# A change to a kernel

A Trainium2 kernel in Tile. Each change is traced through the code before it is run; then its result is given, and at the end why.

## The inputs

From the reference program:

~~~python
D_MODEL = 2048
BATCH = 1
SEQ = 256
DEPTH = 1
CHUNK = 64
HEAD_DIM = 128
MIX_WIDTH = D_MODEL
N_HEADS_FOX = MIX_WIDTH // (2 * HEAD_DIM)
N_HEADS_SB = MIX_WIDTH // (2 * HEAD_DIM)
WIDTH_FOX = N_HEADS_FOX * HEAD_DIM
WIDTH_SB = N_HEADS_SB * HEAD_DIM
IN_COLS = 3 * WIDTH_FOX + N_HEADS_FOX + 3 * WIDTH_SB
D_FF = ((8 * D_MODEL // 3 + 255) // 256) * 256
CONV_WIDTH = 3
Q_BLOCK = 128
EPS = 1e-6
kernel_name = "fox_stickbreak_hybrid_convffn"
_drawn_inputs = setup_inputs
def setup_inputs(seed: int = 0) -> dict:
    key = jax.random.key(seed)
    ks = jax.random.split(key, 14)
    nrm = jax.random.normal
    f32 = jnp.float32
    return {
        "x": nrm(ks[0], (BATCH, SEQ, D_MODEL), f32),
        "attn_norm": 1.0 + 0.02 * nrm(ks[1], (DEPTH, D_MODEL), f32),
        "w_in": nrm(ks[2], (DEPTH, D_MODEL, IN_COLS), f32) * D_MODEL ** -0.5,
        "b_forget": 3.0 + 0.5 * nrm(ks[3], (DEPTH, N_HEADS_FOX), f32),
        "q_norm": 1.0 + 0.02 * nrm(ks[4], (DEPTH, HEAD_DIM), f32),
        "k_norm": 1.0 + 0.02 * nrm(ks[5], (DEPTH, HEAD_DIM), f32),
        "out_norm_fox": 1.0 + 0.02 * nrm(ks[6], (DEPTH, WIDTH_FOX), f32),
        "out_norm_sb": 1.0 + 0.02 * nrm(ks[7], (DEPTH, WIDTH_SB), f32),
        "w_out": nrm(ks[8], (DEPTH, MIX_WIDTH, D_MODEL), f32) * MIX_WIDTH ** -0.5,
        "ffn_norm": 1.0 + 0.02 * nrm(ks[9], (DEPTH, D_MODEL), f32),
        "w_up": nrm(ks[10], (DEPTH, D_MODEL, 2 * D_FF), f32) * D_MODEL ** -0.5,
        "conv_w": nrm(ks[11], (DEPTH, CONV_WIDTH, 2 * D_FF), f32) * CONV_WIDTH ** -0.5,
        "conv_b": 0.02 * nrm(ks[12], (DEPTH, 2 * D_FF), f32),
        "w_down": nrm(ks[13], (DEPTH, D_FF, D_MODEL), f32) * D_FF ** -0.5,
    }
def setup_inputs(seed=0):
    import zlib
    import numpy as np
    out = dict(_drawn_inputs(seed))
    spreads = {}
    factors = {'q_norm': 6.291,
     'k_norm': 5.396,
     'out_norm_fox': 5.074,
     'out_norm_sb': 5.313,
     'ffn_norm': 4.844,
     'conv_b': 5.169}
    for name, (base, spread) in spreads.items():
        noise = np.random.default_rng([zlib.crc32(name.encode()), seed]).standard_normal(out[name].shape)
        drawn = base * np.exp(spread * noise) if base else spread * noise
        out[name] = __import__('jax').numpy.asarray(drawn.astype(out[name].dtype))
    for name, factor in factors.items():
        out[name] = (out[name] * factor).astype(out[name].dtype)
    return out
~~~

## The kernel

This version passes the check below.

~~~python
from collections import deque
from contextlib import ExitStack
import concourse.bass as bass
import concourse.tile as tile
from concourse import mybir
from concourse._compat import with_exitstack
F32 = mybir.dt.float32
F32R = mybir.dt.float32r
AF = mybir.ActivationFunctionType
ALU = mybir.AluOpType
AX = mybir.AxisListType
P = 128
D = 2048
S = 256
NT = S // P
KT = D // P
HD = 128
NH = 8
WF = NH * HD
IN_COLS = 6 * WF + NH
DFF = 5632
NFT = DFF // P
EPS = 1e-6
BIG = -1.0e30
QSCALE = HD ** -0.5
C_ID, C_TRI, C_ONE = (P * i for i in range(3))
C_ROW = 3 * P
R_A, R_B, R_C, R_01, R_2, R_3, R_H = 0, 1, 2, 3, 4, 5, 6
C_MF = C_ROW + R_H + NH
C_MS, C_NTRI, C_NONE = (C_MF + P * i for i in range(1, 4))
C_COLS = C_MF + 4 * P
AHEAD = 200
WINDOW = 2
FFN_PARTS = [(0, 16), (16, 32), (32, 44)]
@with_exitstack
def hybrid_layer(
    ctx: ExitStack,
    tc: tile.TileContext,
    x: bass.AP,
    attn_norm: bass.AP,
    w_in: bass.AP,
    b_forget: bass.AP,
    q_norm: bass.AP,
    k_norm: bass.AP,
    out_norm_fox: bass.AP,
    out_norm_sb: bass.AP,
    w_out: bass.AP,
    ffn_norm: bass.AP,
    w_up: bass.AP,
    conv_w: bass.AP,
    conv_b: bass.AP,
    w_down: bass.AP,
    cst: bass.AP,
    out: bass.AP,
):
    nc = tc.nc
    act, dve = nc.scalar, nc.vector
    act.preload_act_table_set("natural_log_exp_and_others")
    xf = x.rearrange("b s d -> (b s) d")
    of = out.rearrange("b s d -> (b s) d")
    wi, wo, wu, wd = w_in[0], w_out[0], w_up[0], w_down[0]
    const = ctx.enter_context(tc.tile_pool(name="const", bufs=1))
    wpool = ctx.enter_context(tc.tile_pool(name="wpool", bufs=3))
    big = ctx.enter_context(tc.tile_pool(name="big", bufs=1))
    small = ctx.enter_context(tc.tile_pool(name="small", bufs=4))
    psa = ctx.enter_context(tc.tile_pool(name="psa", bufs=4, space=bass.MemoryType.PSUM))
    psb = ctx.enter_context(tc.tile_pool(name="psb", bufs=2, space=bass.MemoryType.PSUM))
    def f32(t):
        return t.bitcast(F32)
    NC2 = 2 * NFT
    cs = const.tile([P, C_MF], F32, name="cs")
    prow = const.tile([50, P], F32, name="prow")
    crow = const.tile([NC2, 4, P], F32, name="crow")
    bf = const.tile([P, NH], F32, name="bf")
    x2 = big.tile([P, NT, D], F32, name="x2")
    xt = [x2[:, t, :] for t in range(NT)]
    xp = xf.rearrange("(t p) d -> p t d", p=P)
    def load_x(k, n):
        nc.sync.dma_start(x2[:, :, k * P : (k + n) * P], xp[:, :, k * P : (k + n) * P])
    with tc.high_priority(offset=AHEAD):
        load_x(0, 2)
        nc.sync.dma_start(cs[:, :P], cst[:, :P])
        nc.sync.dma_start(prow[:KT, :], attn_norm[0].rearrange("(n p) -> n p", p=P))
    ident = cs[:, C_ID : C_ID + P]
    tri = cs[:, C_TRI : C_TRI + P]
    tri_one = cs[:, C_TRI : C_TRI + 2 * P]
    ones = cs[:, C_ONE : C_ONE + P]
    def row(i):
        return cs[:, C_ROW + i : C_ROW + i + 1]
    def load_parameters(masks):
        r0 = KT
        for src, n in (
            (ffn_norm, KT), (out_norm_fox, NH), (out_norm_sb, NH), (q_norm, 1), (k_norm, 1)
        ):
            nc.sync.dma_start(prow[r0 : r0 + n, :], src[0].rearrange("(n p) -> n p", p=P))
            r0 += n
        nc.sync.dma_start(cs[:, P:], cst[:, P:C_MF])
        nc.sync.dma_start(masks, cst[:, C_MF:])
        nc.sync.dma_start(bf, b_forget.to_broadcast([P, NH]))
        nc.sync.dma_start(crow[:, :3, :], conv_w[0].rearrange("w (n p) -> n w p", p=P))
        nc.sync.dma_start(crow[:, 3, :], conv_b[0].rearrange("(n p) -> n p", p=P))
    def rsqrt(out_, ss, scale, n):
        a = small.tile([P, n], F32, name="rs_a", tag=f"rs_a{n}")
        y = small.tile([P, n], F32, name="rs_y", tag=f"rs_y{n}")
        u = small.tile([P, n], F32, name="rs_u", tag=f"rs_u{n}")
        dve.tensor_scalar(a, ss, scale, EPS, op0=ALU.mult, op1=ALU.add)
        act.activation(y, a, AF.Ln)
        act.activation(y, y, AF.Exp, scale=-0.5)
        dve.tensor_tensor(u, a, y, op=ALU.mult)
        dve.tensor_tensor(u, u, y, op=ALU.mult)
        dve.tensor_scalar(u, u, -0.5, 1.5, op0=ALU.mult, op1=ALU.add)
        dve.tensor_tensor(out_, y, u, op=ALU.mult)
    pcol = const.tile([P, 50], F32, name="pcol")
    ga = const.tile([P, KT], F32, name="ga")
    g_ffn = pcol[:, KT : 2 * KT]
    g_fox, g_sb = pcol[:, 2 * KT : 2 * KT + NH], pcol[:, 2 * KT + NH : 2 * KT + 2 * NH]
    g_q, g_k = pcol[:, 48:49], pcol[:, 49:50]
    def columns(dst, rows, n):
        pp = psb.tile([P, 512], F32, name="pp", tag="t")
        nc.tensor.transpose(pp[:, :n], rows, ident[:n, :n])
        dve.tensor_copy(dst, pp[:, :n])
    hT = big.tile([P, KT, 2, S], F32R, name="hT")
    def transposed_split(k, g):
        ps = psb.tile([P, 2, S], F32, name="ps_x", tag="t")
        for j in range(2):
            for t in range(NT):
                nc.tensor.transpose(
                    ps[:, j, t * P : (t + 1) * P], xt[t][:, (k + j) * P : (k + j + 1) * P], ident
                )
        for j in range(2):
            i = k + j
            act.activation(hT[:, i, 0, :], ps[:, j, :], AF.Identity, scale=g[:, i : i + 1])
            dve.scalar_tensor_tensor(
                hT[:, i, 1, :], ps[:, j, :], g[:, i : i + 1], f32(hT[:, i, 0, :]),
                op0=ALU.mult, op1=ALU.subtract,
            )
    def sums_of_squares(ss, c):
        for t in range(NT):
            junk = tmp.tile([P, 512], F32, name="junk", tag="raw", bufs=4)
            act.activation(junk, xt[t][:, c * 512 : (c + 1) * 512], AF.Square, accum_out=ss[:, t, c : c + 1])
    def token_factors(ss, n):
        rstd = const.tile([P, NT], F32, name=f"rstd{n}")
        ssum = small.tile([P, NT], F32, name="ssum", tag="ssum")
        dve.tensor_reduce(ssum, ss, axis=AX.X, op=ALU.add)
        rsqrt(rstd, ssum, 1.0 / D, NT)
        dg = []
        for t in range(NT):
            dg.append(small.tile([P, P], F32, name="dg", tag="dg", bufs=2))
            dve.tensor_scalar(dg[t], ident, rstd[:, t : t + 1], None, op0=ALU.mult)
        return rstd, dg
    def in_every_partition(dg, n):
        R = const.tile([P, S], F32, name=f"R{n}")
        pr = psb.tile([P, S], F32, name="pr", tag="t")
        for t in range(NT):
            nc.tensor.matmul(pr[:, t * P : (t + 1) * P], ones, dg[t], start=t == 0, stop=t == NT - 1)
        dve.tensor_copy(R, pr)
        return R
    waiting = deque()
    def step():
        for g in list(waiting)[:WINDOW]:
            if next(g, g) is g:
                waiting.remove(g)
    def finish():
        while waiting:
            step()
    def weights(src, a, b):
        raw = wpool.tile([P, 2048], F32, name="w_raw", tag="w_raw")
        hi = wpool.tile([P, 2048], F32R, name="w_hi", tag="w_hi", bufs=2)
        lo = wpool.tile([P, 2048], F32R, name="w_lo", tag="w_lo", bufs=2)
        n = a * b
        r3 = raw[:, :n].rearrange("p (a b) -> p a b", a=a)
        with tc.high_priority(offset=AHEAD):
            nc.sync.dma_start(r3, src)
            act.copy(hi[:, :n], raw[:, :n])
            dve.tensor_tensor(lo[:, :n], raw[:, :n], f32(hi[:, :n]), op=ALU.subtract)
        return (
            hi[:, :n].rearrange("p (a b) -> p a b", a=a),
            lo[:, :n].rearrange("p (a b) -> p a b", a=a),
        )
    def rows_of(w, k0, n, c0, cols):
        return w[k0 * P : (k0 + n) * P, c0 : c0 + cols].rearrange("(k p) c -> p k c", p=P)
    def token_major(lhs, w, k0, nk, c0, cols, pieces=None, before=None):
        acc = [psa.tile([P, 512], F32, name=f"acc{t}", tag="acc") for t in range(NT)]
        k = 0
        for n in pieces or [4] * (nk // 4):
            if before:
                before(k, n)
            hi, lo = weights(rows_of(w, k0 + k, n, c0, cols), n, cols)
            for i in range(n):
                first, last = k + i == 0, k + i == nk - 1
                lh = lhs(k + i)
                for t in range(NT):
                    lhi = lh[:, 0, t * P : (t + 1) * P]
                    llo = lh[:, 1, t * P : (t + 1) * P]
                    o = acc[t][:, :cols]
                    nc.tensor.matmul(o, lhi, hi[:, i, :], start=first, stop=False)
                    nc.tensor.matmul(o, lhi, lo[:, i, :], start=False, stop=False)
                    nc.tensor.matmul(o, llo, hi[:, i, :], start=False, stop=last)
            k += n
            step()
        return acc
    n_acc = 0
    def feature_major(w, c0, spare):
        nonlocal n_acc
        pool, tag = (psa, "acc") if n_acc % 3 or not spare else (psb, "s")
        acc = pool.tile([P, 2, S], F32, name="pu", tag=tag)
        n_acc += 1
        for kh in range(2):
            hi, lo = weights(rows_of(w, 8 * kh, 8, c0, 2 * P), 8, 2 * P)
            for i in range(8):
                k = 8 * kh + i
                for j in range(2):
                    fs = slice(j * P, (j + 1) * P)
                    for n, (a, b) in enumerate(((hi, 0), (hi, 1), (lo, 0))):
                        nc.tensor.matmul(
                            acc[:, j, :], a[:, i, fs], hT[:, k, b, :],
                            start=k + j + n == 0, stop=k == KT - 1 and n == 2,
                            skip_group_check=True,
                        )
            step()
        return acc
    with ExitStack() as actx:
        at = actx.enter_context(tc.tile_pool(name="at", bufs=1))
        tmp = actx.enter_context(tc.tile_pool(name="tmp", bufs=2))
        def project(c0, cols, **kw):
            return token_major(lambda k: hT[:, k], wi, 0, KT, c0, cols, **kw)
        def scaled(dst, ps, t):
            act.activation(dst, ps, AF.Identity, scale=rstd1[:, t : t + 1])
        def to_heads(dst, rows, t, scale):
            ps = psb.tile([P, 4, P], F32, name="ps_h", tag="t")
            for h in range(4):
                nc.tensor.transpose(ps[:, h, :], rows[:, h * HD : (h + 1) * HD], ident)
            act.activation(dst[:, :, t * P : (t + 1) * P], ps, AF.Identity, scale=scale)
        def fox_rows(acc, dst, g):
            rows = []
            for t in range(NT):
                raw = tmp.tile([P, 512], F32, name="raw", tag="raw", bufs=4)
                scaled(raw, acc[t], t)
                rows.append(raw)
            for t in range(NT):
                raw = rows[t]
                r3 = raw.rearrange("p (h d) -> p h d", h=4)
                sq = tmp.tile([P, 512], F32, name="sq", tag="raw", bufs=4)
                dve.tensor_tensor(sq, raw, raw, op=ALU.mult)
                ss = small.tile([P, 4], F32, name="ss", tag="ss")
                dve.tensor_reduce(ss, sq.rearrange("p (h d) -> p h d", h=4), axis=AX.X, op=ALU.add)
                r = small.tile([P, 4], F32, name="r", tag="r")
                rsqrt(r, ss, 1.0 / HD, 4)
                dve.tensor_tensor(r3, r3, r.unsqueeze(2).to_broadcast([P, 4, HD]), op=ALU.mult)
            yield
            yield
            for t in range(NT):
                to_heads(dst, rows[t], t, g)
                yield
        oT = [at.tile([P, 2, S], F32R, name=f"oT{h}") for h in range(2 * NH - 4)]
        oT += [hT[:, KT - 4 + i] for i in range(4)]
        ssq = [at.tile([P, S], F32, name=f"ssq{i}") for i in range(2)]
        def attended(po, h, g, group):
            o = oT[group * NH + h]
            act.activation(o[:, 0, :], po, AF.Identity, scale=g[:, h : h + 1])
            dve.scalar_tensor_tensor(
                o[:, 1, :], po, g[:, h : h + 1], f32(o[:, 0, :]), op0=ALU.mult, op1=ALU.subtract
            )
            if h == 0:
                act.activation(ssq[group], po, AF.Square)
            else:
                sq = tmp.tile([P, S], F32, name="osq", tag="t1", bufs=3)
                act.activation(sq, po, AF.Square)
                dve.tensor_tensor(ssq[group], ssq[group], sq, op=ALU.add)
        def opening(k, n):
            if k % 4 and k > 2:
                return
            n = 2 if k < 4 else 4
            with tc.high_priority(offset=AHEAD):
                if k == 0:
                    columns(ga, prow[:KT, :], KT)
                else:
                    load_x(k, n)
                for j in range(k, k + n, 2):
                    transposed_split(j, ga)
        acc_q0 = project(0, 512, pieces=(2,) * 8, before=opening)
        masks = tmp.tile([P, 4 * P], F32, name="masks", tag="raw", bufs=4)
        load_parameters(masks)
        ss1 = const.tile([P, NT, 4], F32, name="ss1")
        for c in range(4):
            sums_of_squares(ss1, c)
        rstd1, dg1 = token_factors(ss1, 1)
        columns(pcol, prow, 50)
        identR = at.tile([P, P], F32R, name="identR")
        masksR = at.tile([P, 4 * P], F32R, name="masksR")
        dve.tensor_copy(identR, ident)
        dve.tensor_copy(masksR, masks)
        maskF, maskS, ntri = masksR[:, :P], masksR[:, P : 2 * P], masksR[:, 2 * P :]
        gq = const.tile([P, 1], F32, name="gq")
        dve.tensor_scalar(gq, g_q, QSCALE, None, op0=ALU.mult)
        def heads_tile(name):
            return at.tile([P, 4, S], F32, name=name, tag="qk", bufs=4)
        qT0 = heads_tile("qA0")
        waiting.append(fox_rows(acc_q0, qT0, gq))
        step()
        vA = at.tile([P, NT, WF], F32, name="vA")
        lf = at.tile([P, NT, NH], F32, name="lf")
        for j in range(3):
            acc = project(2 * WF + 344 * j, 344)
            n = 344 if j < 2 else 336
            for t in range(NT):
                scaled(vA[:, t, 344 * j : 344 * j + n], acc[t][:, :n], t)
                if j == 2:
                    dve.scalar_tensor_tensor(
                        lf[:, t, :], acc[t][:, 336:344], rstd1[:, t : t + 1], bf,
                        op0=ALU.mult, op1=ALU.add,
                    )
        chi = at.tile([P, S], F32R, name="chi")
        cL = at.tile([P, S], F32R, name="cL")
        cR = at.tile([P, S], F32, name="cR")
        def gates():
            la = tmp.tile([P, NT, NH], F32, name="la", tag="la")
            act.activation(la, lf, AF.Abs)
            act.activation(la, la, AF.Exp, scale=-1.0)
            act.activation(la, la, AF.Ln, bias=1.0)
            dve.scalar_tensor_tensor(lf, lf, 0.0, la, op0=ALU.min, op1=ALU.subtract)
            lrep = tmp.tile([P, NT, 16, NH], F32, name="lrep", tag="t1", bufs=3)
            for t in range(NT):
                dve.tensor_copy(lrep[:, t], lf[:, t, :].unsqueeze(1).to_broadcast([P, 16, NH]))
            yield
            pc = psb.tile([P, 512], F32, name="pc", tag="t")
            l0 = lrep[:, 0].rearrange("p a b -> p (a b)")
            l1 = lrep[:, 1].rearrange("p a b -> p (a b)")
            nc.tensor.matmul(pc[:, :S], l0, tri_one, start=True, stop=False)
            nc.tensor.matmul(pc[:, P:S], l1, tri, start=False, stop=True)
            clo = tmp.tile([P, S], F32, name="clo", tag="t1", bufs=3)
            act.copy(chi, pc[:, :S])
            dve.tensor_tensor(clo, pc[:, :S], f32(chi), op=ALU.subtract)
            ct = tmp.tile([P, S], F32, name="ct", tag="t1", bufs=3)
            dve.tensor_scalar(ct, clo, row(R_B), row(R_C), op0=ALU.mult, op1=ALU.add)
            dve.scalar_tensor_tensor(cL, f32(chi), row(R_A), ct, op0=ALU.mult, op1=ALU.add)
            ct2 = tmp.tile([P, S], F32, name="ct2", tag="t1", bufs=3)
            dve.tensor_scalar(ct2, clo, row(R_3), row(R_01), op0=ALU.mult, op1=ALU.add)
            dve.scalar_tensor_tensor(cR, f32(chi), row(R_2), ct2, op0=ALU.mult, op1=ALU.add)
        waiting.append(gates())
        step()
        def fox_head(h, qT, kT, first):
            while any(g in waiting for g in first):
                yield
            cRh = tmp.tile([P, S], F32R, name="cRh", tag="cRh")
            dve.tensor_scalar(cRh, cR, row(R_H + h), None, op0=ALU.mult)
            yield
            ps = psb.tile([P, 3, P], F32, name="ps_s", tag="s")
            q, k = qT[:, h % 4, :], kT[:, h % 4, :]
            s0, s1 = ps[:, 0, :], ps[:, 1:3, :].rearrange("p a b -> p (a b)")
            nc.tensor.matmul(s0, q[:, :P], k[:, :P], start=True, stop=False)
            nc.tensor.matmul(s1, q[:, P:], k, start=False, stop=False)
            nc.tensor.matmul(s0, identR, maskF, start=False, stop=False)
            nc.tensor.matmul(ps[:, 2, :], identR, maskF, start=False, stop=False)
            nc.tensor.matmul(s0, cL[:, :P], cRh[:, :P], start=False, stop=False)
            nc.tensor.matmul(s1, cL[:, P:], cRh, start=False, stop=True)
            nm = small.tile([P, NT], F32, name="nm", tag="nm")
            dve.tensor_reduce(nm[:, 0:1], s0, axis=AX.X, op=ALU.max, negate=True)
            dve.tensor_reduce(nm[:, 1:2], s1, axis=AX.X, op=ALU.max, negate=True)
            l = small.tile([P, NT], F32, name="l", tag="l")
            pr = tmp.tile([P, 3, P], F32, name="pr", tag="pr")
            p0, p1 = pr[:, 0, :], pr[:, 1:3, :].rearrange("p a b -> p (a b)")
            act.activation(p0, s0, AF.Exp, bias=nm[:, 0:1], accum_out=l[:, 0:1])
            act.activation(p1, s1, AF.Exp, bias=nm[:, 1:2], accum_out=l[:, 1:2])
            rl = small.tile([P, NT], F32, name="rl", tag="rl")
            dve.reciprocal(rl, l)
            dve.tensor_scalar(p0, p0, rl[:, 0:1], None, op0=ALU.mult)
            dve.tensor_scalar(p1, p1, rl[:, 1:2], None, op0=ALU.mult)
            yield
            yield
            pt = psb.tile([P, 3, P], F32, name="ps_p", tag="s")
            for i in range(3):
                nc.tensor.transpose(pt[:, i, :], pr[:, i, :], ident)
            pT = tmp.tile([P, 3, P], F32, name="pT", tag="pT")
            act.copy(pT, pt)
            yield
            po = psb.tile([P, S], F32, name="ps_o", tag="t")
            hs = slice(h * HD, (h + 1) * HD)
            nc.tensor.matmul(po, vA[:, 0, hs], pT[:, 0:2, :].rearrange("p a b -> p (a b)"), start=True, stop=False)
            nc.tensor.matmul(po[:, P:], vA[:, 1, hs], pT[:, 2, :], start=False, stop=True)
            attended(po, h, g_fox, 0)
        for half in range(2):
            if half:
                qT = heads_tile("qA1")
                waiting.append(fox_rows(project(512, 512), qT, gq))
                step()
            else:
                qT = qT0
            kT = heads_tile(f"kA{half}")
            waiting.append(fox_rows(project(WF + 512 * half, 512), kT, g_k))
            step()
            first = list(waiting)
            for h in range(4 * half, 4 * half + 4):
                waiting.append(fox_head(h, qT, kT, first))
        B0 = 3 * WF + NH
        R1 = in_every_partition(dg1, 1)
        R1q = const.tile([P, S], F32, name="R1q")
        dve.tensor_scalar(R1q, R1, QSCALE, None, op0=ALU.mult)
        def sb_heads(c0, scale, name):
            dst = heads_tile(name)
            for i in range(0, 4, 2):
                acc = feature_major(wi, c0 + i * P, False)
                dve.tensor_tensor(
                    dst[:, i : i + 2, :], acc, scale.unsqueeze(1).to_broadcast([P, 2, S]), op=ALU.mult
                )
            return dst
        def sb_head(h, qT, kT, v):
            q, k = qT[:, h % 4, :], kT[:, h % 4, :]
            ps = psb.tile([P, 3, P], F32, name="ps_z", tag="s")
            z0, z1 = ps[:, 0:2, :].rearrange("p a b -> p (a b)"), ps[:, 2, :]
            zz = ps.rearrange("p a b -> p (a b)")
            mm = nc.tensor.matmul
            mm(z0, k[:, :P], q, start=True, stop=False)
            mm(z1, k[:, P:], q[:, P:], start=False, stop=False)
            mm(ps[:, 0, :], identR, maskS, start=False, stop=False)
            mm(z1, identR, maskS, start=False, stop=True)
            e = tmp.tile([P, 3 * P], F32, name="e", tag="pr")
            act.activation(e, zz, AF.Abs)
            act.activation(e, e, AF.Exp, scale=-1.0)
            act.activation(e, e, AF.Ln, bias=1.0)
            sp = tmp.tile([P, 3 * P], F32, name="sp", tag="sp", bufs=1)
            dve.scalar_tensor_tensor(sp, zz, 0.0, e, op0=ALU.max, op1=ALU.add)
            sps = tmp.tile([P, 2, 3 * P], F32R, name="sps", tag="sps")
            act.copy(sps[:, 0, :], sp)
            dve.tensor_tensor(sps[:, 1, :], sp, f32(sps[:, 0, :]), op=ALU.subtract)
            yield
            for i in range(2):
                s = sps[:, i, :]
                mm(z0, ntri[:, :P], s[:, : 2 * P], start=False, stop=False, skip_group_check=True)
                mm(ps[:, 1, :], ntri[:, P:], s[:, 2 * P :], start=False, stop=False, skip_group_check=True)
                mm(z1, ntri[:, :P], s[:, 2 * P :], start=False, stop=i == 1, skip_group_check=True)
            w = tmp.tile([P, 3, P], F32, name="w", tag="pT")
            act.activation(w, ps, AF.Exp)
            yield
            po = psb.tile([P, S], F32, name="ps_o", tag="t")
            hs = slice((h % 4) * HD, (h % 4 + 1) * HD)
            mm(po, v[:, 0, hs], w[:, 0:2, :].rearrange("p a b -> p (a b)"), start=True, stop=False)
            mm(po[:, P:], v[:, 1, hs], w[:, 2, :], start=False, stop=True)
            attended(po, h, g_sb, 1)
        for half in range(2):
            qT = sb_heads(B0 + 512 * half, R1q, f"qB{half}")
            kT = sb_heads(B0 + WF + 512 * half, R1, f"kB{half}")
            v = at.tile([P, NT, 512], F32, name=f"vB{half}", tag="vB", bufs=1)
            acc = project(B0 + 2 * WF + 512 * half, 512)
            for t in range(NT):
                scaled(v[:, t, :], acc[t], t)
            for h in range(4 * half, 4 * half + 4):
                waiting.append(sb_head(h, qT, kT, v))
        ss2 = const.tile([P, NT, 4], F32, name="ss2")
        def next_rows(c):
            for k in range(4 * c, 4 * c + 4, 2):
                transposed_split(k, g_ffn)
            yield
        for group in range(2):
            rg = const.tile([P, NT], F32, name=f"rg{group}")
            if group == 1:
                finish()
            for c in range(4):
                acc = token_major(lambda k: oT[group * NH + k], wo, group * NH, NH, 512 * c, 512)
                if c == 0:
                    pg = psb.tile([P, NT], F32, name="pg", tag="t")
                    for t in range(NT):
                        nc.tensor.matmul(
                            pg[:, t : t + 1], ssq[group][:, t * P : (t + 1) * P], ones[:, 0:1],
                            start=t == 0, stop=t == NT - 1,
                        )
                    rsqrt(rg, pg, 1.0 / WF, NT)
                for t in range(NT):
                    xs = xt[t][:, c * 512 : (c + 1) * 512]
                    dve.scalar_tensor_tensor(
                        xs, acc[t], rg[:, t : t + 1], xs, op0=ALU.mult, op1=ALU.add
                    )
                if group == 1:
                    sums_of_squares(ss2, c)
                    waiting.append(next_rows(c))
    rstd2, dg2 = token_factors(ss2, 2)
    ccol = const.tile([P, 4, NC2], F32, name="ccol")
    R = None
    def convolution_parameters():
        for i in range(4):
            pc = psb.tile([P, 512], F32, name="pcc", tag="t")
            nc.tensor.transpose(pc[:, :NC2], crow[:, i, :], ident[:NC2, :NC2])
            dve.tensor_copy(ccol[:, i, :], pc[:, :NC2])
    ff = ctx.enter_context(tc.tile_pool(name="ff", bufs=2))
    nu = 4
    up = [ff.tile([P, 2, 2 + S], F32, name=f"up{i}") for i in range(nu)]
    for u in up:
        dve.memset(u[:, :, 0:2], 0.0)
    n_up = 0
    def convolved(ps, f0):
        nonlocal n_up
        u = up[n_up % nu]
        n_up += 1
        dve.tensor_tensor(u[:, :, 2:], ps, R.unsqueeze(1).to_broadcast([P, 2, S]), op=ALU.mult)
        a = ff.tile([P, 2, S], F32, name="cv", tag="cv", bufs=4)
        for j in range(2):
            f = f0 + j
            act.activation(
                a[:, j, :], u[:, j, 2:], AF.Identity,
                scale=ccol[:, 2, f : f + 1], bias=ccol[:, 3, f : f + 1],
            )
            for w in range(2):
                dve.scalar_tensor_tensor(
                    a[:, j, :], u[:, j, w : w + S], ccol[:, w, f : f + 1], a[:, j, :],
                    op0=ALU.mult, op1=ALU.add,
                )
        return a
    def up_pair(f0):
        nonlocal R
        acc = feature_major(wu, f0 * P, True)
        if R is None:
            R = in_every_partition(dg2, 2)
            convolution_parameters()
        return convolved(acc, f0)
    gT = {}
    for n_part, (f_lo, f_hi) in enumerate(FFN_PARTS):
        for f in range(f_lo, f_hi, 2):
            gate = up_pair(f)
            val = up_pair(NFT + f)
            act.activation(gate, gate, AF.Silu)
            dve.tensor_tensor(gate, gate, val, op=ALU.mult)
            g2 = ff.tile([P, 2, 2, S], F32R, name="g2", tag="g2", bufs=12)
            act.copy(g2[:, 0], gate)
            dve.tensor_tensor(g2[:, 1], gate, f32(g2[:, 0]), op=ALU.subtract)
            for j in range(2):
                gT[f + j] = g2[:, :, j, :]
        for c in range(4):
            acc = token_major(lambda k: gT[f_lo + k], wd, f_lo, f_hi - f_lo, 512 * c, 512)
            for t in range(NT):
                xs = xt[t][:, c * 512 : (c + 1) * 512]
                dve.tensor_tensor(xs, acc[t], xs, op=ALU.add)
                if n_part == len(FFN_PARTS) - 1:
                    nc.sync.dma_start(of[t * P : (t + 1) * P, c * 512 : (c + 1) * 512], xs)
def _constants():
    import numpy as np
    c = np.zeros((P, C_COLS), np.float32)
    i, j = np.arange(P)[:, None], np.arange(P)[None, :]
    c[:, C_ID : C_ID + P] = i == j
    c[:, C_TRI : C_TRI + P] = i <= j
    c[:, C_ONE : C_ONE + P] = 1.0
    c[:, C_NTRI : C_NTRI + P] = np.where(i >= j, -1.0, 0.0)
    c[:, C_NONE : C_NONE + P] = -1.0
    c[:, C_MF : C_MF + P] = np.where(j > i, BIG, 0.0)
    c[:, C_MS : C_MS + P] = np.where(i >= j, BIG, 0.0)
    p = np.arange(P)
    r = c[:, C_ROW:C_MF]
    r[:, R_A] = p < 8
    r[:, R_B] = (p >= 8) & (p < 16)
    r[:, R_C] = (p >= 16) & (p < 32)
    r[:, R_01] = p < 16
    r[:, R_2] = np.where((p >= 16) & (p < 24), -1.0, 0.0)
    r[:, R_3] = np.where((p >= 24) & (p < 32), -1.0, 0.0)
    for h in range(NH):
        r[:, R_H + h] = (p % NH == h) & (p < 32)
    return c
_INS = [
    "x", "attn_norm", "w_in", "b_forget", "q_norm", "k_norm", "out_norm_fox", "out_norm_sb",
    "w_out", "ffn_norm", "w_up", "conv_w", "conv_b", "w_down",
]
_OUTS = [((1, S, D), "float32")]
def kernel(**inputs):
    import numpy as _np
    import concourse.bacc as _bacc
    import concourse.tile as _tile
    from concourse import mybir as _mybir
    from concourse.bass_utils import run_bass_kernel_spmd as _run
    nc = _bacc.Bacc("TRN2", target_bir_lowering=False, num_devices=1)
    given = {name: _np.ascontiguousarray(inputs[name]) for name in _INS}
    given["cst"] = _constants()
    arrays, args = {}, []
    for name, a in given.items():
        arrays[f"in_{name}_dram"] = a
        args.append(nc.dram_tensor(f"in_{name}_dram", a.shape, _mybir.dt.from_np(a.dtype), kind="ExternalInput").ap())
    for i, (shape, dtype) in enumerate(_OUTS):
        dt = _mybir.dt.from_np(_np.dtype(dtype))
        args.append(nc.dram_tensor(f"out_{i}_dram", shape, dt, kind="ExternalOutput").ap())
    with _tile.TileContext(nc) as tc:
        hybrid_layer(tc, *args)
    r = _run(nc, [arrays], core_ids=[0])
    got = tuple(r.results[0][f"out_{i}_dram"] for i in range(len(_OUTS)))
    return got[0]
~~~

## The check

Each version is built for the chip and then run in the instruction-level simulator with its race detector on. The run must end, and the outputs must be finite and agree with the reference within bounds. A version can fail by a data race, a semaphore race, a deadlock, NaN or inf, wrong values, a read of memory that it has not written, or a refusal by the build. The simulator fills memory that was never written with NaN and refuses most reads of bytes that still belong to an earlier tile. Tile gives a tile its slot at its first write; tiles of one tag take their slots in the order in which the code first writes them, while other ready work may be reordered; a deadlock over slots is found when the kernel is built. The race detector takes semaphore waits and drains, with what follows from them, as order. Queue order serves between TensorE's matmuls and transposes, except in the row-tile case below; on another engine it does not order a compute instruction's write after an earlier compute instruction's read, whatever the distance. It also counts as data races, when nothing orders them, two engines on one PSUM bank and 32-partition quadrant, reads included; two matmuls from different row tiles of one tiling mode into one bank and quadrant; and two Pool instructions in which different Q7 cores both read or both write the same 16 partitions, the cores being counted from each operand's start partition. A wait on an engine's compute instruction covers its earlier compute instructions. Most reads of SBUF or PSUM bytes last written under another tensor's name are refused, padding included.

## Change 1, to the kernel above

~~~diff
--- before.py
+++ after.py
@@ -63,7 +63,7 @@
     wpool = ctx.enter_context(tc.tile_pool(name="wpool", bufs=3))
     big = ctx.enter_context(tc.tile_pool(name="big", bufs=1))
     small = ctx.enter_context(tc.tile_pool(name="small", bufs=4))
-    psa = ctx.enter_context(tc.tile_pool(name="psa", bufs=4, space=bass.MemoryType.PSUM))
+    psa = ctx.enter_context(tc.tile_pool(name="psa", bufs=2, space=bass.MemoryType.PSUM))
     psb = ctx.enter_context(tc.tile_pool(name="psb", bufs=2, space=bass.MemoryType.PSUM))
     def f32(t):
         return t.bitcast(F32)
@@ -180,7 +180,7 @@
     def rows_of(w, k0, n, c0, cols):
         return w[k0 * P : (k0 + n) * P, c0 : c0 + cols].rearrange("(k p) c -> p k c", p=P)
     def token_major(lhs, w, k0, nk, c0, cols, pieces=None, before=None):
-        acc = [psa.tile([P, 512], F32, name=f"acc{t}", tag="acc") for t in range(NT)]
+        acc = psa.tile([P, NT, 512], F32, name="acc", tag="acc")
         k = 0
         for n in pieces or [4] * (nk // 4):
             if before:
@@ -192,35 +192,39 @@
                 for t in range(NT):
                     lhi = lh[:, 0, t * P : (t + 1) * P]
                     llo = lh[:, 1, t * P : (t + 1) * P]
-                    o = acc[t][:, :cols]
+                    o = acc[:, t, :cols]
                     nc.tensor.matmul(o, lhi, hi[:, i, :], start=first, stop=False)
                     nc.tensor.matmul(o, lhi, lo[:, i, :], start=False, stop=False)
                     nc.tensor.matmul(o, llo, hi[:, i, :], start=False, stop=last)
             k += n
             step()
         return acc
-    n_acc = 0
-    def feature_major(w, c0, spare):
-        nonlocal n_acc
-        pool, tag = (psa, "acc") if n_acc % 3 or not spare else (psb, "s")
-        acc = pool.tile([P, 2, S], F32, name="pu", tag=tag)
-        n_acc += 1
+    def feature_major(w, c0, pool, tag):
+        acc = pool.tile([P, 2, 512], F32, name="pu", tag=tag)
         for kh in range(2):
             hi, lo = weights(rows_of(w, 8 * kh, 8, c0, 2 * P), 8, 2 * P)
             for i in range(8):
                 k = 8 * kh + i
                 for j in range(2):
-                    fs = slice(j * P, (j + 1) * P)
-                    for n, (a, b) in enumerate(((hi, 0), (hi, 1), (lo, 0))):
-                        nc.tensor.matmul(
-                            acc[:, j, :], a[:, i, fs], hT[:, k, b, :],
-                            start=k + j + n == 0, stop=k == KT - 1 and n == 2,
-                            skip_group_check=True,
-                        )
+                    nc.tensor.matmul(
+                        acc[:, j, :], hi[:, i, j * P : (j + 1) * P],
+                        hT[:, k].rearrange("p a b -> p (a b)"), start=k == 0, stop=False,
+                    )
+                for j in range(2):
+                    nc.tensor.matmul(
+                        acc[:, j, S:], lo[:, i, j * P : (j + 1) * P], hT[:, k, 0, :],
+                        start=False, stop=k == KT - 1,
+                    )
             step()
         return acc
+    def summed(pool, acc, tag, **kw):
+        t2 = pool.tile([P, 2, S], F32, name="t2", tag=tag, **kw)
+        act.copy(t2, acc[:, :, S:])
+        dve.tensor_tensor(t2, acc[:, :, :S], t2, op=ALU.add)
+        return t2
     with ExitStack() as actx:
         at = actx.enter_context(tc.tile_pool(name="at", bufs=1))
+        pss = actx.enter_context(tc.tile_pool(name="pss", bufs=2, space=bass.MemoryType.PSUM))
         tmp = actx.enter_context(tc.tile_pool(name="tmp", bufs=2))
         def project(c0, cols, **kw):
             return token_major(lambda k: hT[:, k], wi, 0, KT, c0, cols, **kw)
@@ -235,7 +239,7 @@
             rows = []
             for t in range(NT):
                 raw = tmp.tile([P, 512], F32, name="raw", tag="raw", bufs=4)
-                scaled(raw, acc[t], t)
+                scaled(raw, acc[:, t, :], t)
                 rows.append(raw)
             for t in range(NT):
                 raw = rows[t]
@@ -304,10 +308,10 @@
             acc = project(2 * WF + 344 * j, 344)
             n = 344 if j < 2 else 336
             for t in range(NT):
-                scaled(vA[:, t, 344 * j : 344 * j + n], acc[t][:, :n], t)
+                scaled(vA[:, t, 344 * j : 344 * j + n], acc[:, t, :n], t)
                 if j == 2:
                     dve.scalar_tensor_tensor(
-                        lf[:, t, :], acc[t][:, 336:344], rstd1[:, t : t + 1], bf,
+                        lf[:, t, :], acc[:, t, 336:344], rstd1[:, t : t + 1], bf,
                         op0=ALU.mult, op1=ALU.add,
                     )
         chi = at.tile([P, S], F32R, name="chi")
@@ -345,7 +349,7 @@
             cRh = tmp.tile([P, S], F32R, name="cRh", tag="cRh")
             dve.tensor_scalar(cRh, cR, row(R_H + h), None, op0=ALU.mult)
             yield
-            ps = psb.tile([P, 3, P], F32, name="ps_s", tag="s")
+            ps = pss.tile([P, 3, P], F32, name="ps_s", tag="s")
             q, k = qT[:, h % 4, :], kT[:, h % 4, :]
             s0, s1 = ps[:, 0, :], ps[:, 1:3, :].rearrange("p a b -> p (a b)")
             nc.tensor.matmul(s0, q[:, :P], k[:, :P], start=True, stop=False)
@@ -368,7 +372,7 @@
             dve.tensor_scalar(p1, p1, rl[:, 1:2], None, op0=ALU.mult)
             yield
             yield
-            pt = psb.tile([P, 3, P], F32, name="ps_p", tag="s")
+            pt = pss.tile([P, 3, P], F32, name="ps_p", tag="s")
             for i in range(3):
                 nc.tensor.transpose(pt[:, i, :], pr[:, i, :], ident)
             pT = tmp.tile([P, 3, P], F32, name="pT", tag="pT")
@@ -399,14 +403,15 @@
         def sb_heads(c0, scale, name):
             dst = heads_tile(name)
             for i in range(0, 4, 2):
-                acc = feature_major(wi, c0 + i * P, False)
+                acc = feature_major(wi, c0 + i * P, psa, "acc")
+                t2 = summed(tmp, acc, "raw", bufs=4)
                 dve.tensor_tensor(
-                    dst[:, i : i + 2, :], acc, scale.unsqueeze(1).to_broadcast([P, 2, S]), op=ALU.mult
+                    dst[:, i : i + 2, :], t2, scale.unsqueeze(1).to_broadcast([P, 2, S]), op=ALU.mult
                 )
             return dst
         def sb_head(h, qT, kT, v):
             q, k = qT[:, h % 4, :], kT[:, h % 4, :]
-            ps = psb.tile([P, 3, P], F32, name="ps_z", tag="s")
+            ps = pss.tile([P, 3, P], F32, name="ps_z", tag="s")
             z0, z1 = ps[:, 0:2, :].rearrange("p a b -> p (a b)"), ps[:, 2, :]
             zz = ps.rearrange("p a b -> p (a b)")
             mm = nc.tensor.matmul
@@ -443,7 +448,7 @@
             v = at.tile([P, NT, 512], F32, name=f"vB{half}", tag="vB", bufs=1)
             acc = project(B0 + 2 * WF + 512 * half, 512)
             for t in range(NT):
-                scaled(v[:, t, :], acc[t], t)
+                scaled(v[:, t, :], acc[:, t, :], t)
             for h in range(4 * half, 4 * half + 4):
                 waiting.append(sb_head(h, qT, kT, v))
         ss2 = const.tile([P, NT, 4], F32, name="ss2")
@@ -468,7 +473,7 @@
                 for t in range(NT):
                     xs = xt[t][:, c * 512 : (c + 1) * 512]
                     dve.scalar_tensor_tensor(
-                        xs, acc[t], rg[:, t : t + 1], xs, op0=ALU.mult, op1=ALU.add
+                        xs, acc[:, t, :], rg[:, t : t + 1], xs, op0=ALU.mult, op1=ALU.add
                     )
                 if group == 1:
                     sums_of_squares(ss2, c)
@@ -482,6 +487,7 @@
             nc.tensor.transpose(pc[:, :NC2], crow[:, i, :], ident[:NC2, :NC2])
             dve.tensor_copy(ccol[:, i, :], pc[:, :NC2])
     ff = ctx.enter_context(tc.tile_pool(name="ff", bufs=2))
+    psf = ctx.enter_context(tc.tile_pool(name="psf", bufs=1, space=bass.MemoryType.PSUM))
     nu = 4
     up = [ff.tile([P, 2, 2 + S], F32, name=f"up{i}") for i in range(nu)]
     for u in up:
@@ -491,7 +497,8 @@
         nonlocal n_up
         u = up[n_up % nu]
         n_up += 1
-        dve.tensor_tensor(u[:, :, 2:], ps, R.unsqueeze(1).to_broadcast([P, 2, S]), op=ALU.mult)
+        t2 = summed(ff, ps, "t2")
+        dve.tensor_tensor(u[:, :, 2:], t2, R.unsqueeze(1).to_broadcast([P, 2, S]), op=ALU.mult)
         a = ff.tile([P, 2, S], F32, name="cv", tag="cv", bufs=4)
         for j in range(2):
             f = f0 + j
@@ -506,13 +513,16 @@
                 )
         return a
     def up_pair(f0):
-        nonlocal R
-        acc = feature_major(wu, f0 * P, True)
+        nonlocal R, n_pair
+        pool, tag = (psf, "pu") if n_pair % 3 == 2 else (psa, "acc")
+        n_pair += 1
+        acc = feature_major(wu, f0 * P, pool, tag)
         if R is None:
             R = in_every_partition(dg2, 2)
             convolution_parameters()
         return convolved(acc, f0)
     gT = {}
+    n_pair = 0
     for n_part, (f_lo, f_hi) in enumerate(FFN_PARTS):
         for f in range(f_lo, f_hi, 2):
             gate = up_pair(f)
@@ -526,11 +536,11 @@
                 gT[f + j] = g2[:, :, j, :]
         for c in range(4):
             acc = token_major(lambda k: gT[f_lo + k], wd, f_lo, f_hi - f_lo, 512 * c, 512)
-            for t in range(NT):
-                xs = xt[t][:, c * 512 : (c + 1) * 512]
-                dve.tensor_tensor(xs, acc[t], xs, op=ALU.add)
-                if n_part == len(FFN_PARTS) - 1:
-                    nc.sync.dma_start(of[t * P : (t + 1) * P, c * 512 : (c + 1) * 512], xs)
+            xs = x2[:, :, c * 512 : (c + 1) * 512]
+            dve.tensor_tensor(xs, acc, xs, op=ALU.add)
+            if n_part == len(FFN_PARTS) - 1:
+                for t in range(NT):
+                    nc.sync.dma_start(of[t * P : (t + 1) * P, c * 512 : (c + 1) * 512], xs[:, t, :])
 def _constants():
     import numpy as np
     c = np.zeros((P, C_COLS), np.float32)
~~~

### Trace

1. Hunks in order.
- `psa` goes from 4 slots to 2.
- `token_major`: one tile `acc` [P,2,512] fp32 replaces two [P,512] tiles, and `o = acc[:, t, :cols]`.
- `feature_major` takes pool and tag. `acc` becomes [P,2,512], with new matmul groups and no `skip_group_check`. `summed` is new: `t2` in SBUF, a ScalarE copy and a VectorE add.
- New PSUM pool `pss` (bufs 2) inside `actx`. `ps_s`, `ps_p` and `ps_z` move there under tag "s".
- `acc[t]` becomes `acc[:, t, ...]` in `fox_rows`, `vA`, `lf`, `v` and the `w_out` update.
- `sb_heads` calls `summed(tmp, acc, "raw", bufs=4)`.
- New PSUM pool `psf` (bufs 1). `convolved` calls `summed(ff, ps, "t2")`. `up_pair` picks the pool by `n_pair`.
- The down-projection add covers both token tiles in one instruction, and the stores read `xs[:, t, :]`.

2. PSUM banks. Do the pools fit in 8 banks?
An "acc" slot is 2×512×4 = 4096 bytes, two banks, so `psa` takes 4 banks. `psb` now holds only tag "t". Its largest tile is [P,512] fp32, one bank, so 2 banks. `pss` tiles are 3×128×4 = 1536 bytes, padded to one bank, so 2 banks. The attention phase totals 4+2+2 = 8.
`psf` is opened after `with ExitStack() as actx` has closed `pss`, and takes 2 banks: 4+2+2 = 8 again. Both phases fit exactly.

3. `token_major` groups. `acc[:, 0]` is bytes 0–2047 and `acc[:, 1]` is bytes 2048–4095, one bank each. At k=0, t=0 starts bank 0 and t=1 starts bank 1. The Trainium skill, "PSUM — Partial Sum Buffer", states that a first matmul clears the written-bits only of the bank holding its output, so t=1 does not disturb t=0. With cols=344 the output is 344 columns inside one bank. Reads of `[:, t, :n]` and `[:, t, 336:344]` stay inside written columns.

4. `feature_major` arithmetic. `hT[:, k]` is [P,2,S], contiguous, and flattens to 512 columns: hi tokens in 0–255, lo tokens in 256–511. The moving size of 512 is the limit for one matmul and fills one bank.
- k=0: j=0 writes all of bank 0 with `start=True`, j=1 all of bank 1. Columns 0–255 hold Whi·hhi and 256–511 hold Whi·hlo. Then `acc[:, j, S:]` with `start=False` meets set bits and adds Wlo·hhi.
- k=8 (kh=1, i=0): new weights, `start=False`, all four matmuls add.
- k=15: the two wide matmuls have `stop=False`, and the two narrow ones have `stop=True`.
`summed` then gives Whi·hhi + (Whi·hlo + Wlo·hhi), the same three products as before. The page cited in step 3 says matmuls complete in program order, and all use the full 128 rows, so no row tiles meet.

5. Group check. Does dropping `skip_group_check` invite a refusal? Before, j=0 and j=1 shared a bank and j=0 stopped while j=1 continued. Now each bank has one start, issued first, and one stop, issued last. The stop covers only columns 256–511. The passing `fox_head` has `matmul(po, ..., start=True, stop=False)` followed by `matmul(po[:, P:], ..., stop=True)` without the skip, and then reads all of `po`. That is the same shape: a wide start and a narrow stop on the upper half. The check's code is not printed, so this rests on one start and one stop per bank.

6. `summed` operands. `act.copy(t2, acc[:, :, S:])` reads a step of 512 elements, byte 1024 of each bank, within the tile's row. The VectorE add has one PSUM input and one SBUF input, which is legal. Both engines touch both banks, but the add reads `t2`, which the copy wrote, so it waits on the copy. `t2` is fully written under its own name before its first read. The following multiply is a same-engine read after write on `t2`, which Tile guards with a semaphore.

7. Two engines on the merged `acc` elsewhere. At j=2 ScalarE reads `acc[:, t, :336]` and VectorE reads `acc[:, t, 336:344]`, in one bank. Both accesses belong to one tile, and Tile serialises same-bank pairs of engines within a tensor. The pair is ordered.

8. "acc" slots, now 2 tiles of two banks. Can a third tile wait on a reader issued later?
- `acc_q0` is read in the first step of `fox_rows`, run by `step()` straight after the append.
- The three `vA` tiles are read right after each projection.
- half=0: at the k projection the earlier generators have drained, and the `step()` after the append starts `fox_rows`.
- half=1: four heads wait, about six steps each, two at a time. `fox_rows` for qA1 is queued behind them. A1 = `project(512)` gives 4 steps plus 1, and A2 = the k projection gives 4 plus 1, so 10 steps. `fox_head` waits until `first` has left the queue, and with window 2 the k rows of half 0 need about 4 more steps.
- Step count from the append: the queue is [k0 (1 step done), h0..h3]. Steps 1–3 yield and step 4 ends k0. The list in step 4 is [k0, h0], so h0 sees it gone and issues `cRh`. h0 yields five times, at steps 4–8, and ends at step 9. h1 runs steps 5–10. h2 starts at step 10, h3 at step 11, and they end at 15 and 16. `fox_rows` q1 first reads A1 at step 16.

9. The third tile. After step 10 comes `sb_heads`, whose first `feature_major` writes a "pu" tile of tag "acc".
- Before the change: A1 held 2 slots and A2 held 2 slots, all 4, so the same count would block the passing kernel. This disagrees with the passing code and needs a recount.
- Recount: `project` has nk=16 with pieces [4]*4, so 4 steps. `waiting.append(fox_rows(project(...)))` evaluates `project` first. The yields in `fox_head` are one after `cRh`, two after the softmax and one after `pT`: four, not five. h0 yields at steps 4–7 and ends at 8. h1 runs 5–9, h2 runs 9–13 and h3 runs 10–14. q1 first runs at step 14.
- The first "pu" matmuls are issued before step 11, while A1 is unread in code order. In the passing code A1 and A2 fill all 4 slots at that point too. It builds because Tile may run other ready work first. The readers `scaled(raw, acc)` depend on "raw" slots and not on "pu".

10. What is new in that window? `t2` now shares tag "raw". Each `feature_major` gives 2 steps. The first pu call covers steps 11–12, and `summed` then writes `t2` of tag "raw" in code order before step 13. The q1 `raw` tiles are first written at step 14.
Tiles of one tag are first written in code order, so q1's `raw` comes after this `t2`. `act.copy(t2, acc[:, :, S:])` needs the pu matmuls. Those need an "acc" slot, and both are held by A1 and A2. A1 is released only after `scaled(raw, acc[:, t, :], t)`, which must follow `t2`. A2's readers come later still. The cycle is closed. The uncorrected count of step 8 places q1 later again, so the cycle holds under both counts.

11. Remaining places. `n_pair` is bound in the enclosing function before the first call. In the FFN each `acc` is read at once by `convolved`. The merged add reads [P,2,512] over two banks with one PSUM input, and the stores follow it through `x2`. `t2` adds 4 KiB to `ff`.

12. Weighing. Steps 2–7 and 11 close. Step 10 gives a cycle between tags "acc" and "raw" that does not depend on timing. A refusal for space could come earlier but is not shown by the code. The forecast is a deadlock over slots, found at build.

Verdict before the run: it deadlocks (chance of passing: 7 in 100).

### Result

The version deadlocked.

~~~text
DeadlockException: Deadlock detected!
Tile w_hi_1448 (needed by I-1451, InstTensorCopy from kernel.py::174) is waiting for a slot of tag 'w_hi' (without tag= or offset=, a tile's tag is its name) of pool 'wpool' (bufs=2); all of that tag's slots are held by w_hi_1343, w_hi_1399.
Tile pu_1341 (needed by I-1348, InstMatmult from kernel.py::209) is waiting for a slot of tag 'acc' of pool 'psa' (bufs=2); all of that tag's slots are held by acc_1146, acc_990.
Tile w_raw_1661 (needed by I-1664, InstDMACopy from kernel.py::173) is waiting for a slot of tag 'w_raw' (without tag= or offset=, a tile's tag is its name) of pool 'wpool' (bufs=3); all of that tag's slots are held by w_raw_1447, w_raw_1499, w_raw_1587.
Tile cRh_2078 (needed by I-2079, InstTensorScalarPtr from kernel.py::350) is waiting for a slot of tag 'cRh' (without tag= or offset=, a tile's tag is its name) of pool 'tmp' (bufs=2); all of that tag's slots are held by cRh_1840, cRh_1890.
If the tiles on a line above must be live at the same time, raise bufs= for their tag or give some of them another tag.
  line 587, in kernel: with _tile.TileContext(nc) as tc:
~~~

## Trying a fix

Step 10 found it: `pu_1341` wants an "acc" slot, which `acc_990` (A1) and `acc_1146` (A2) hold, while their `raw` readers must follow `t2` in tag "raw". The `w_hi`, `w_raw` and `cRh` lines are likely knock-on waits. Summing inside `dst` removes that order and takes no space.

~~~diff
--- before.py
+++ after.py
@@ -405,8 +405,8 @@
             for i in range(0, 4, 2):
                 acc = feature_major(wi, c0 + i * P, psa, "acc")
-                t2 = summed(tmp, acc, "raw", bufs=4)
-                dve.tensor_tensor(
-                    dst[:, i : i + 2, :], t2, scale.unsqueeze(1).to_broadcast([P, 2, S]), op=ALU.mult
-                )
+                d = dst[:, i : i + 2, :]
+                act.copy(d, acc[:, :, S:])
+                dve.tensor_tensor(d, acc[:, :, :S], d, op=ALU.add)
+                dve.tensor_tensor(d, d, scale.unsqueeze(1).to_broadcast([P, 2, S]), op=ALU.mult)
             return dst
         def sb_head(h, qT, kT, v):
~~~

Tag "raw" is again first written in the passing kernel's order, so q1's `scaled` can free A1. `dst` keeps its place in tag "qk": qB0 takes the third slot, and for its slot kB0 waits only for heads issued by step 14. The attention phase adds up to about 202 KiB of 208, which `t2` slots would have strained. The risks left are the unprinted group check behind step 5 and a later wait with two "acc" slots; recounting the projections shows none. Chance of passing: 84 in 100.

The patched version passed the check.

The run confirms that the build finds slots for the patched order and that the outputs agree; it was not run on a chip. It shows that the tiles fit, but it does not confirm the figure of 202 KiB or test any hunk alone. The patch cures the fault. It gives up the separate `t2` in `sb_heads`: an "acc" slot now stays held until `dst` has its slot. In the FFN `summed` already has its own tag, so no other place shows the slip.

## Why change 1 failed

The deciding rule is stated in the check: tiles of one tag are first written in the order in which the code writes them. The message does not print the "raw" edge; the repair points to it.

Before the change, full "acc" slots did no harm, because no "raw" tile written ahead of the readers' own depended on `pu`, so the readers could run first.

On a chip. The build stops while the instructions are being ordered, so no program exists and nothing reaches a chip.

The trace in hindsight. The forecast was right, and step 10 decided it. Step 8 is false in "h0 yields five times" and "about six steps each": `fox_head` has four yields after its wait loop and takes five steps. Hence "first reads A1 at step 16" is false; it is step 14, as step 9 corrected. The ends that step 8 gives for h0 to h3 (9, 10, 15 and 16) are false with it: they end at 8, 9, 13 and 14, and h2 and h3 start at 9 and 10. Step 9's "the same count would block the passing kernel" is false: full "acc" slots alone form no cycle, as that step later states. Step 5 rested on the unprinted group check. The patched version's pass settles that doubt and the 8-bank fit of step 2 for the build and simulator.

To carry over. When a change puts a new tile under an existing tag in a kernel with deferred generators, count the `step()` calls to find the code order of first writes in that tag. Then check whether a later tile of the tag is the one that frees a slot the new tile's producer needs.
